# A change to a kernel

A Trainium2 kernel in Tile. Each change is traced through the code before it is run; then its result is given, and at the end why.

## The inputs

From the reference program:

~~~python
D_MODEL = 1024
BATCH = 1
SEQ = 1024
DEPTH = 1
HEAD_DIM = D_MODEL // 16
ATTN_HEADS = 6
ATTN_WIDTH = ATTN_HEADS * HEAD_DIM
ATTN_PATTERNS = ((128, 1), (512, 4), (2048, 16))
HEADS_PER_PATTERN = ATTN_HEADS // len(ATTN_PATTERNS)
CONV_GROUPS = 4
CONV_WIDTH = CONV_GROUPS * HEAD_DIM
CONV_TAPS = 31
LRU_HEADS = 6
LRU_WIDTH = LRU_HEADS * HEAD_DIM
LRU_CONV_TAPS = 4
LRU_C = 8.0
MIX_WIDTH = ATTN_WIDTH + CONV_WIDTH + LRU_WIDTH
D_FF = 4 * D_MODEL
RMS_EPS = 1e-6
LN_EPS = 1e-5
Q0 = 0
K0 = Q0 + ATTN_WIDTH
V0 = K0 + ATTN_WIDTH
CA0 = V0 + ATTN_WIDTH
CG0 = CA0 + CONV_WIDTH
LG0 = CG0 + CONV_WIDTH
LX0 = LG0 + LRU_WIDTH
IN_COLS = LX0 + LRU_WIDTH
DEPTH_2 = 2
N_META = 16
POOL_WIDTH = D_MODEL // 2
POOL_WINDOWS = (2, 4, 8, 16)
POOL_GROUPS = len(POOL_WINDOWS)
POOL_GROUP_DIM = POOL_WIDTH // POOL_GROUPS
N_HEADS = 8
QK_NOPE_DIM = 64
QK_ROPE_DIM = 32
QK_HEAD_DIM = QK_NOPE_DIM + QK_ROPE_DIM
V_HEAD_DIM = 64
MLA_WIDTH = N_HEADS * V_HEAD_DIM
KV_LORA_RANK = 256
def setup_inputs(seed=0):
    out = dict(first_inputs(seed))
    for name, value in second_inputs(seed + 1).items():
        if name != "x":
            out[name + "_2"] = value
    return out
def setup_inputs(seed=0):
    import zlib
    import numpy as np
    out = dict(_drawn_inputs(seed))
    spreads = {}
    factors = {'norm1_g': 5.015,
     'conv_dw_b': 4.877,
     'conv_ln_g': 7.251,
     'conv_ln_b': 8.0,
     'lru_ba': 8.0,
     'lru_bx': 8.0,
     'norm2_g': 3.235,
     'final_g': 2.85,
     'meta_tokens_2': 4.621,
     'norm_gain_2': 8.0,
     'pool_scale_2': 8.0,
     'q_a_norm_gain_2': 8.0,
     'kv_a_norm_gain_2': 8.0,
     'w_q_b_2': 2.707,
     'q_norm_gain_2': 8.0,
     'k_norm_gain_2': 8.0}
    for name, (base, spread) in spreads.items():
        noise = np.random.default_rng([zlib.crc32(name.encode()), seed]).standard_normal(out[name].shape)
        drawn = base * np.exp(spread * noise) if base else spread * noise
        out[name] = __import__('jax').numpy.asarray(drawn.astype(out[name].dtype))
    for name, factor in factors.items():
        out[name] = (out[name] * factor).astype(out[name].dtype)
    return out
~~~

## The kernel

This version passes the check below. Parts that the changes do not touch are left out, as marked.

~~~python
import math
from types import SimpleNamespace
from contextlib import ExitStack
import numpy as np
import concourse.bass as bass
import concourse.tile as tile
from concourse import mybir
from concourse._compat import with_exitstack
F32 = mybir.dt.float32
F32R = mybir.dt.float32r
BF = mybir.dt.bfloat16
I32 = mybir.dt.int32
AF = mybir.ActivationFunctionType
OP = mybir.AluOpType
AX = mybir.AxisListType.X
P = 128
S = 1024
D = 1024
NM = 16
L2 = S + NM
# ... lines 21 to 28 left out
COLS = [("n1", 8), ("n2", 8), ("fg", 8), ("ng0", 8), ("ng1", 8),
# ... lines 30 to 33 left out
        ("bo", 6), ("bp", 6), ("invf", 1), ("sgn", 1)]
# ... lines 35 to 40 left out
def f(t):
    return t.bitcast(F32)
class B:
    def __init__(self, ctx, tc, ins, out, debug=None):
# ... lines 45 to 50 left out
        self.cp = E(tc.tile_pool(name="cst", bufs=1))
        self.wp = E(tc.tile_pool(name="w", bufs=3))
        self.up = E(tc.tile_pool(name="u", bufs=NU))
        self.sp = E(tc.tile_pool(name="s", bufs=NS))
        self.ddp = E(tc.tile_pool(name="d", bufs=ND))
        self.tp = E(tc.tile_pool(name="t", bufs=2))
        self.pp = E(tc.tile_pool(name="ps", bufs=5, space=bass.MemoryType.PSUM))
# ... lines 58 to 66 left out
    def u(self, name, shape=(P, L2), dt=F32):
        return self.up.tile(list(shape), dt, name=self.nm(name), tag="u")
    def ur(self, name, shape=(P, L2)):
        return self.u(name, shape, F32R)
    def s(self, name, shape=(P, 512), dt=F32):
        return self.sp.tile(list(shape), dt, name=self.nm(name), tag="s")
    def sr(self, name, shape=(P, 512)):
        return self.s(name, shape, F32R)
    def c(self, name, shape, dt=F32):
        return self.cp.tile(list(shape), dt, name=name)
    def tiny(self, name, shape=(P, 16), dt=F32):
        n = int(np.prod(shape[1:]))
        tag, bufs = ("t16", 16) if n <= 16 else (("t88", 6) if n <= 88 else ("t225", 1))
        return self.tp.tile(list(shape), dt, name=self.nm(name), tag=tag, bufs=bufs)
    def vt(self, name, shape=(P, NT2, 65), dt=F32R):
        return self.up.tile(list(shape), dt, name=self.nm(name), tag="v", bufs=4)
    def mmb(self, name="mm", shape=(P, 512)):
        return self.pp.tile(list(shape), F32, name=self.nm(name), tag="mm", bufs=NMM)
    def axb(self, name="ax", shape=(P, 512)):
        return self.pp.tile(list(shape), F32, name=self.nm(name), tag="ax", bufs=8 - NMM)
    def col(self, name, j=0):
        return self.cols[:, COFF[name] + j:COFF[name] + j + 1]
    def w(self, src, width=1024, hi_eng=None):
        nc = self.nc
        with self.tc.high_priority(offset=self.woff):
# ... lines 92 to 97 left out
            self.loe.tensor_tensor(lo[:, :width], raw[:, :width], f(hi[:, :width]), op=OP.subtract)
        return hi, lo
    def mm3(self, ps, terms, first=True, last=True):
# ... lines 101 to 106 left out
    def projm(self, wh, wl, wk, xh, xl, chunks):
        pss = []
        for c0, n in chunks:
# ... lines 110 to 112 left out
            pss.append(ps)
        return pss
    def proj(self, wh, wl, wk, xh, xl, chunks, evac):
        for ci, (c0, n) in enumerate(chunks):
# ... lines 117 to 119 left out
            evac(ci, c0, n, ps[:, :n])
# ... lines 121 to 129 left out
    def projk(self, wh, wl, wk, xh, xl, chunks, evac):
        pss = self.projkm(wh, wl, wk, xh, xl, chunks)
        for ci, (ps, (c0, n)) in enumerate(zip(pss, chunks)):
            evac(ci, c0, n, ps[:, :n])
    def pump(self, n):
        wait = []
        while n > 0 and len(wait) < len(self.bg):
# ... lines 137 to 140 left out
            elif v == YD:
                wait.append(g)
# ... lines 143 to 148 left out
    def gsplit(self, hi, lo, src, gcol):
        nc = self.nc
        nc.scalar.activation(hi, src, AF.Copy, scale=gcol)
        nc.vector.scalar_tensor_tensor(lo, src, gcol, f(hi), op0=OP.mult, op1=OP.subtract)
# ... lines 153 to 162 left out
    def softplus_neg(self, out, lam, n):
# ... lines 164 to 172 left out
        ts(k, k, MG, None, op0=OP.subtract)
# ... lines 174 to 196 left out
        ps = self.axb("cs")
        for j, (c0, n) in enumerate(tiles):
# ... lines 199 to 207 left out
    def bcast(self, dst, colt, tiles, pin=False):
        nc = self.nc
        g = 4
        for b in range(0, len(tiles), g):
# ... lines 212 to 219 left out
            wd = part[-1][0] + part[-1][1] - base
            nc.scalar.activation(dst[:, base:base + wd], ps[:, :wd], AF.Copy)
    def consts(self):
# ... lines 223 to 229 left out
        self.zb = self.c("zb", (1, 512), BF)
        nc.vector.memset(self.zb, 0.0)
        self.zs = self.c("zs", (P, L2))
    def consts2(self):
        nc = self.nc
        self.ident = self.c("ident", (P, P))
        nc.sync.dma_start(self.ident, self.i["cst"][:, 0:P])
        self.idb = self.c("idb", (P, P), BF)
        nc.vector.tensor_copy(self.idb, self.ident)
        mkf = self.u("mkf", (P, 384))
        nc.sync.dma_start(mkf, self.i["mask"])
        self.mk = self.c("mk", (P, 3, P), BF)
        nc.vector.tensor_copy(self.mk, mkf.rearrange("p (a b) -> p a b", a=3))
    T1 = [(128 * j, 128) for j in range(8)]
    T2 = [(128 * j, 128) for j in range(8)] + [(1024, 16)]
    def block1(self):
        nc, tc = self.nc, self.tc
        col = self.col
        with ExitStack() as c1:
            self.c1p = c1.enter_context(tc.tile_pool(name="c1", bufs=1, reuse_waits="tile"))
            self._block1()
    def _block1(self):
# ... lines 252 to 259 left out
        def wload(m, parts):
# ... lines 261 to 263 left out
            w0.append((hi, lo))
            wd = 1024 // parts
            for q in range(parts):
                c = slice(wd * q, wd * q + wd)
# ... lines 268 to 270 left out
                nc.vector.tensor_tensor(lo[:, c], raw[:, c], f(hi[:, c]), op=OP.subtract)
                yield 2
        def xload(k, parts):
            x = self.u("x")
            h, l = self.ur("xh"), self.ur("xl")
            xh.append(h)
            xl.append(l)
# ... lines 278 to 324 left out
        st = self.tiny("st")
        nc.vector.tensor_scalar(st[:, :8], cs[:, :8], 1.0 / D, 1e-6, op0=OP.mult, op1=OP.add)
        inv = self.tiny("inv")
        self.rsqrt(inv[:, :8], st[:, :8], 8, "r")
# ... lines 329 to 335 left out
        for ct in range(2):
            sg = self.u("sg")
            def ev_g(ci, c0, n, ps, sg=sg):
                scaled(sg[:, c0:c0 + n], ps, c0, n)
                nc.scalar.activation(sg[:, c0:c0 + n], sg[:, c0:c0 + n], AF.Sigmoid)
            def ev_a(ci, c0, n, ps, ct=ct, sg=sg):
# ... lines 342 to 365 left out
        self.bg.append(conv_bg(0))
        self.bg.append(conv_bg(1))
# ... lines 368 to 376 left out
        def ln_bg():
# ... lines 378 to 381 left out
            st = self.tiny("st")
            nc.vector.tensor_scalar(st[:, :8], cs[:, :8], 1.0 / 256, None, op0=OP.mult)
            mub = self.u("mub")
            yield YD
            self.bcast(mub, st, self.T1, pin=PIN)
            yield 1.2
            q0, q1 = self.u("q"), self.u("q")
            for ct, q in ((0, q0), (1, q1)):
                nc.vector.tensor_tensor(cv[ct][:, :S], cv[ct][:, :S], mub[:, :S], op=OP.subtract)
                nc.scalar.activation(q[:, :S], cv[ct][:, :S], AF.Square)
                yield 1.2
            nc.vector.tensor_tensor(q0[:, :S], q0[:, :S], q1[:, :S], op=OP.add)
            yield YD
            cs = self.colsum(q0, self.T1, pin=PIN)
            st = self.tiny("st")
            nc.vector.tensor_scalar(st[:, :8], cs[:, :8], 1.0 / 256, 1e-5, op0=OP.mult, op1=OP.add)
            inv = self.tiny("inv")
            yield 1.2
            self.rsqrt(inv[:, :8], st[:, :8], 8, "r")
# ... lines 401 to 459 left out
        for i in range(3):
            for kind, lst, m0 in (("lx", lx, 16), ("lg", lg, 13)):
                wh, wl = self.w(win[m0 + i])
                t = self.u(kind)
                lst.append(t)
                def ev(ci, c0, n, ps, t=t):
                    scaled(t[:, c0:c0 + n], ps, c0, n)
                self.proj(wh, wl, wk, xh, xl, CH1, ev)
            self.bg.append(lru_bg(i))
            if i == 0:
                self.bg.append(ln_bg())
        X2 = []
        ghi = {}
        def mix_in(k):
            t = self.d("mx")
            nc.sync.dma_start(t[:, :S], mixd[k])
            h, l = self.ur("mh"), self.ur("ml")
            nc.vector.tensor_copy(h[:, :S], t[:, :S])
            nc.vector.tensor_tensor(l[:, :S], t[:, :S], f(h[:, :S]), op=OP.subtract)
            ghi[k] = (h, l)
        def wa_gen():
            for m in range(8):
# ... lines 482 to 484 left out
                X2.append(x)
                wh, wl = self.w(self.i["w_out_a"][m], 640)
                for c in CH1:
                    def ev(ci, c0, n, ps, x=x, xs=xs):
# ... lines 489 to 511 left out
        for m in range(8):
# ... lines 513 to 516 left out
            def ev(ci, c0, n, ps, x=x):
# ... lines 518 to 520 left out
            h, l = self.ur("xh"), self.ur("xl")
            for c0, n in CH1:
                self.gsplit(h[:, c0:c0 + n], l[:, c0:c0 + n], x[:, c0:c0 + n], col("n2", m))
            xh.append(h)
            xl.append(l)
# ... lines 526 to 534 left out
        def up(b, j, pss=None):
# ... lines 536 to 539 left out
            else:
                h, l = self.ur("fh"), self.ur("fl")
            fft[b, j] = (h, l)
            def ev(ci, c0, n, ps):
# ... lines 544 to 547 left out
                nc.vector.tensor_tensor(l[:, c0:c0 + n], t, f(h[:, c0:c0 + n]), op=OP.subtract)
            if pss is None:
                self.proj(wh, wl, wk, xh, xl, CH1, ev)
            else:
                for ci, (c0, n) in enumerate(CH1):
                    ev(ci, c0, n, pss[ci])
        def tail(bs):
            ks = [(b, j) for b in bs for j in range(KB)]
            for m in range(8):
                wh, wl = self.w(self.i["w_tail"][m], 768)
                x = X2[m]
                def ev(ci, c0, n, ps, x=x):
# ... lines 560 to 562 left out
        def down(b):
            for m in range(8):
# ... lines 565 to 568 left out
                def ev(ci, c0, n, ps, x=x):
# ... lines 570 to 573 left out
        for j in range(2):
            wh, wl = self.w(self.i["w_up"][j])
            first.append((self.projm if j else self.projkm)(wh, wl, wk, xh, xl, CH1))
        cs = self.colsum(acc, self.T1)
        st = self.tiny("st")
        nc.vector.tensor_scalar(st[:, :8], cs[:, :8], 1.0 / D, 1e-6, op0=OP.mult, op1=OP.add)
        inv = self.tiny("inv")
        self.rsqrt(inv[:, :8], st[:, :8], 8, "r")
# ... lines 582 to 595 left out
    def attn1(self, xh, xl, wk, win, scaled, hook):
# ... lines 597 to 599 left out
        bm = self.c1p.tile([P, 6, 256], BF, name="bm")
        nc.sync.dma_start(bmf[0][:, :768], self.i["cst"][:, 256:256 + 768])
        nc.sync.dma_start(bmf[1][:, :768], self.i["cst"][:, 256 + 768:256 + 1536])
        idb = self.idb
# ... lines 604 to 607 left out
        nc.sync.dma_start(self_f, self.i["sel1"])
        nc.vector.tensor_copy(selr, self_f)
        e2 = self.c1p.tile([97, P], F32R, name="e2")
        e2f = self.s("e2f", (97, P))
        nc.sync.dma_start(e2f, self.i["e2"])
        nc.vector.tensor_copy(e2, e2f)
# ... lines 614 to 616 left out
        def mxg(g, d):
            mx = self.tiny("mx", (P, 16))
            yield YD
            for j in range(2):
# ... lines 621 to 623 left out
                for b in range(0, 8, per):
                    ps = self.axb("mxp")
                    pw = ps.rearrange("p (a w) -> p a w", a=per)
                    sk = self.has_prev(g, b)
                    for a in range(per):
# ... lines 629 to 634 left out
                        nc.tensor.matmul(pw[:, a, o0:W], idb, bm[:, 2 * g + j, 256 - (W - o0):256],
                                         start=False, stop=True)
                    if per == 4 or (sk and self.has_prev(g, b + 1)):
                        nc.vector.tensor_reduce(mx[:, 8 * j + b:8 * j + b + per], pw, axis=AX, op=OP.max)
                    else:
                        for a in range(per):
                            o0 = 0 if self.has_prev(g, b + a) else 128
                            nc.vector.tensor_reduce(mx[:, 8 * j + b + a:8 * j + b + a + 1], pw[:, a, o0:W], axis=AX, op=OP.max)
# ... lines 643 to 652 left out
            if g == 0:
                Mts.append(mr)
# ... lines 655 to 660 left out
        def shg():
            Mt = Mts[0]
            for g, (wnd, d) in enumerate(PATTERNS):
                qp = self.u("qp", (2, S))
                nc.sync.dma_start(qp, self.i["qp"][:, g, :])
                row = self.u("row", (2, S))
                sh = self.ur("sh", (66, S))
# ... lines 668 to 670 left out
                nc.vector.scalar_tensor_tensor(row.rearrange("p (r l) -> p r l", r=d), Mt.rearrange("p (l r) -> p r l", r=d), -1.0,
                                               qp.rearrange("p (r l) -> p r l", r=d), op0=OP.mult, op1=OP.subtract)
# ... lines 673 to 675 left out
                nc.vector.tensor_tensor(sh[64:66, :], row, f(sh[0:2, :]), op=OP.subtract)
# ... lines 677 to 681 left out
        for kind, g in [("q", 0), ("k", 0), ("q", 1), ("k", 1), ("q", 2), ("k", 2), ("v", 0), ("v", 1), ("v", 2)]:
            d = PATTERNS[g][1]
            if True:
# ... lines 685 to 689 left out
                def ev(ci, c0, n, ps, t=t, d=d, pv=pv):
# ... lines 691 to 693 left out
                if kind != "v":
                    h, l = self.ur(kind + "h"), self.ur(kind + "l")
                    for c0 in (0, 512):
                        nc.scalar.activation(h[:, c0:c0 + 512], t[:, c0:c0 + 512], AF.Copy)
                        nc.vector.tensor_tensor(l[:, c0:c0 + 512], t[:, c0:c0 + 512], f(h[:, c0:c0 + 512]), op=OP.subtract)
                    (QH if kind == "q" else KH)[g] = h
                    (QL if kind == "q" else KL)[g] = l
                else:
                    h, l = self.ur("vh", (P, 8, 2, 65)), self.ur("vl", (P, 8, 2, 65))
                    nc.vector.memset(f(h[:, :, :, 64:65]), 1.0)
                    nc.vector.memset(f(l[:, :, :, 64:65]), 0.0)
                    for b in range(2):
# ... lines 706 to 710 left out
                        nc.vector.tensor_tensor(l[:, 4 * b:4 * b + 4, :, 0:64], pvw, f(h[:, 4 * b:4 * b + 4, :, 0:64]), op=OP.subtract)
                    VH[g], VL[g] = h, l
                if kind == "k":
                    mg = mxg(g, d)
                    mgs.append(mg)
                    if g == 2:
                        mgs.append(shg())
# ... lines 718 to 728 left out
        self.rh1 = self.ur("rh", (97, S))
        nc.gpsimd.memset(f(self.rh1), 0.0)
        self.e2 = e2
        steps = [(g, j, b) for g in range(3) for j in range(2) for b in range(0, 8, 2 if g < 2 else 4)]
        state = {}
        def s_part(g, j, b):
# ... lines 735 to 737 left out
            ps = self.axb("st")
# ... lines 739 to 743 left out
            for a in range(per):
# ... lines 745 to 747 left out
                ksl = slice(128 * kt, 128 * kt + 128)
# ... lines 749 to 751 left out
                nc.tensor.matmul(out, KH[g][R, ksl], qv(QH[g], R), start=True, stop=False)
                nc.tensor.matmul(out, KH[g][R, ksl], qv(QL[g], R), start=False, stop=False)
                nc.tensor.matmul(out, KL[g][R, ksl], qv(QH[g], R), start=False, stop=False)
                nc.tensor.matmul(out, sel, qv(SH[g], slice(0, 66)), start=False, stop=False)
                mo = 2 if g == 2 else 0
                nc.tensor.matmul(out, idb, self.mk[:, mo:mo + nq, :], start=False, stop=True)
            p = self.s("p")
            ph, pl = self.sr("ph"), self.sr("pl")
            wd = 512
            if per == 2:
                wd = 256 + 128 * sum(nx)
                assert nx in ([True, True], [True, False])
                nc.scalar.activation(p[:, 0:256], ps[:, 0:256], AF.Exp, scale=0.125, bias=col("bo", 2 * g + j))
                nc.scalar.activation(p[:, 256:wd], ps[:, 256:wd], AF.Exp, scale=0.125, bias=col("bp", 2 * g + j))
            else:
                nc.scalar.activation(p, ps, AF.Exp, scale=0.125, bias=col("bo", 2 * g + j))
            nc.vector.tensor_copy(ph[:, :wd], p[:, :wd])
            nc.vector.tensor_tensor(pl[:, :wd], p[:, :wd], f(ph[:, :wd]), op=OP.subtract)
            return ph, pl, nx, per
        def o_part(stp, sp):
# ... lines 772 to 775 left out
            if b == 0:
                if j == 0:
                    self.yatt.append(self.u("ya"))
# ... lines 779 to 818 left out
        for stp in steps:
            pend.append((stp, s_part(*stp)))
# ... lines 821 to 825 left out
    def attn1_end(self, ghi, wa):
# ... lines 827 to 832 left out
        rlh, rll = self.tiny("rlh", (P, 16), F32R), self.tiny("rll", (P, 16), F32R)
        nc.vector.tensor_copy(rlh, rl)
        nc.vector.tensor_tensor(rll, rl, f(rlh), op=OP.subtract)
        rh = self.rh1
        for q, t in ((0, rlh), (64, rll)):
            for j in range(2):
                nc.sync.dma_start(f(rh[q + 32 * j:q + 32 * j + 1, :]).rearrange("o (a b) -> o a b", a=64), f(t[64 * j:64 * j + 64, :]))
        for _ in range(NWA):
            next(wa)
        hl = [(self.ur("mh"), self.ur("ml")) for _ in range(3)]
        for c0, n in CH1:
            ps = self.axb("rb")
            self.tc.keep_in_program_order(nc.tensor.matmul(ps, self.e2, rh[:, c0:c0 + n], start=True, stop=True))
            for g in range(3):
# ... lines 847 to 850 left out
                nc.vector.tensor_tensor(l[:, c0:c0 + n], y[:, c0:c0 + n], f(h[:, c0:c0 + n]), op=OP.subtract)
# ... lines 852 to 859 left out
    def d(self, name, shape=(P, L2), dt=F32):
        return self.ddp.tile(list(shape), dt, name=self.nm(name), tag="d")
    def b2_prep(self):
# ... lines 863 to 865 left out
        self.qnd = [dp.tile([4, P, L2], F32, name=f"qnd{l}") for l in range(2)]
        self.qrd = [dp.tile([2, P, L2], F32, name=f"qrd{l}") for l in range(2)]
        self.kd = [dp.tile([4, P, L2], F32, name=f"kd{l}") for l in range(2)]
        self.krd = [dp.tile([32, L2], F32, name=f"krd{l}") for l in range(2)]
        self.vd = [dp.tile([NT2, P, 512], F32, name=f"vd{l}") for l in range(2)]
        self.td = [dp.tile([4, P, L2], F32, name=f"td{l}") for l in range(2)]
        self.zd = [dp.tile([4, P, L2], F32, name=f"zd{l}") for l in range(2)]
        self.gpd = [dp.tile([8, P, L2], F32, name=f"gpd{l}") for l in range(2)]
        self.gmd = [dp.tile([8, P, L2], F32, name=f"gmd{l}") for l in range(2)]
        self.od = [dp.tile([4, P, L2], F32, name=f"od{l}") for l in range(2)]
        self.hd = [dp.tile([8, P, L2], F32, name=f"hd{l}") for l in range(2)]
        self.csd = dp.tile([2, P, L2], F32, name="csd")
        pi_ = self.u("posi", dt=I32)
        nc.sync.dma_start(pi_, self.i["pos"].to_broadcast([P, L2]))
# ... lines 880 to 885 left out
        ts(k, k, MG, None, op0=OP.subtract)
        C1 = 6.28125
        C2 = float(np.float32(np.round((2 * math.pi - C1) * 2.0 ** 21) / 2.0 ** 21))
# ... lines 889 to 892 left out
        PI = float(np.float32(3.1415925))
# ... lines 894 to 907 left out
    def b2_first(self, m, x):
        nc = self.nc
        col = self.col
        h, l = self.ur("xh"), self.ur("xl")
        for c0, n in CH1:
            self.gsplit(h[:, NM + c0:NM + c0 + n], l[:, NM + c0:NM + c0 + n], x[:, c0:c0 + n], self.fgng[:, m:m + 1])
        self.gsplit(h[:, 0:NM], l[:, 0:NM], self.meta[:, m, :], col("ng0", m))
        self.xg[0].append(h)
        self.xg[1].append(l)
# ... lines 917 to 928 left out
    def b2_hres(self, X2):
# ... lines 930 to 932 left out
        st = self.tiny("st")
        nc.vector.tensor_scalar(st[:, :9], cs1[:, :9], 1.0 / D, 1e-6, op0=OP.mult, op1=OP.add)
        inv1 = self.tiny("inv1")
        self.rsqrt(inv1[:, :9], st[:, :9], 9, "r")
# ... lines 937 to 956 left out
        self.bg.append(hres_bg())
        self.rate = 1
    def layer(self, l):
# ... lines 960 to 980 left out
        def lat(m0, cnt, gname, name, n, CC=CHF):
# ... lines 982 to 985 left out
            for m in range(cnt):
                wh, wl = self.w(win[m0 + m])
                h, lo = self.ur(name + "h"), self.ur(name + "l")
                def ev(ci, c0, nn, ps):
# ... lines 990 to 997 left out
                hs.append(h)
                ls.append(lo)
# ... lines 1000 to 1008 left out
        def rope(t, cs, q0=0):
            cos, sin = cs
            b = self.d("rsw")
            tv = t[:, q0:].rearrange("(h o r) c -> h o r c", h=4, o=2)
            bv = b[:, q0:].rearrange("(h o r) c -> h o r c", h=4, o=2)
# ... lines 1014 to 1016 left out
            def turn(dst):
                nc.vector.tensor_tensor(t[:, q0:], t[:, q0:], cos[:, q0:], op=OP.mult)
                nc.vector.tensor_tensor(b[:, q0:], b[:, q0:], sin[:, q0:], op=OP.mult)
                nc.vector.tensor_tensor(t[:, q0:], t[:, q0:], b[:, q0:], op=OP.add)
                nc.sync.dma_start(dst[:, q0:], t[:dst.shape[0], q0:])
# ... lines 1022 to 1024 left out
        class HS:
            def __init__(h, total, CC):
                h.ps, h.total, h.CC, h.pend, h.seen = None, total, CC, [], {}
            def chunk(h, b, c0, n, ps):
                t = self.s("sq")
                nc.scalar.activation(t[:, :n], ps, AF.Square)
                qh, sq = self.sr("sqh"), self.sr("sql")
                nc.vector.tensor_copy(qh[:, :n], t[:, :n])
                nc.vector.tensor_tensor(sq[:, :n], t[:, :n], f(qh[:, :n]), op=OP.subtract)
                h.pend.append((b, c0, n, qh, sq))
            def add(h, keep):
                if h.ps is None:
                    h.ps = [self.axb("hs") for _ in h.CC]
                while len(h.pend) > keep:
                    b, c0, n, qh, sq = h.pend.pop(0)
# ... lines 1040 to 1042 left out
                    nc.tensor.matmul(ps[0:9, :n], self.bo[:, b, :], qh[:, :n], start=i == 0, stop=False)
                    nc.tensor.matmul(ps[0:9, :n], self.bo[:, b, :], sq[:, :n], start=False, stop=i == h.total - 1)
            def done(h):
                st = self.tiny("kst", (P, NT2, 9))
                nc.gpsimd.memset(st, 1.0)
                rw = self.u("rw", (9, L2))
# ... lines 1049 to 1055 left out
                nc.vector.tensor_copy(st[:, 0:8, :], pt[:, :72].rearrange("p (a b) -> p a b", b=9))
                nc.vector.tensor_copy(st[:NM, 8:9, :], pt[:NM, 72:81].rearrange("p (a b) -> p a b", b=9))
                return st
        hs = HS(5, CHF)
        def ev_kr(ci, c0, n, ps):
# ... lines 1061 to 1066 left out
        for m in range(4):
            t = self.d("kn")
            def ev(ci, c0, n, ps):
                nc.scalar.activation(t[:, c0:c0 + n], ps, AF.Copy, scale=col(f"kn{l}"))
# ... lines 1071 to 1080 left out
        def headinv(st, a, out, extra):
# ... lines 1082 to 1084 left out
            nc.vector.tensor_tensor(ss, st[:, :, 0:8], bc8(a2), op=OP.mult)
            zc = self.zc
            if extra:
                z2 = self.tiny("z2")
                nc.vector.tensor_tensor(z2[:, :9], zc[:, :9], zc[:, :9], op=OP.mult)
                nc.vector.tensor_tensor(z2[:, :9].rearrange("p (a o) -> p a o", o=1), z2[:, :9].rearrange("p (a o) -> p a o", o=1),
                                        st[:, :, 8:9], op=OP.mult)
# ... lines 1092 to 1101 left out
        for j, (c0, n) in enumerate(T2):
# ... lines 1103 to 1112 left out
        def silu_gate(m, dst):
            wh, wl = self.w(win[m])
            t = self.d("gt")
            def ev(ci, c0, n, ps):
# ... lines 1117 to 1124 left out
        th, tl, mp = [], [], {}
        def fill():
            for dst, m0 in ((self.gpd[l], 21), (self.gmd[l], 29)):
                for m in range(8):
                    wh, wl = self.w(win[m0 + m])
                    t = self.d("gt")
                    for c0, n in CM:
                        ps = self.mmb()
                        for k in range(8):
                            self.mm3(ps[:, :n], [(wh[:, wk(k)], wl[:, wk(k)], xh[k][:, c0:c0 + n], xl[k][:, c0:c0 + n])],
                                     first=k == 0, last=k == 7)
                            if k == 7:
                                nc.vector.tensor_tensor(t[:, c0:c0 + n], ps[:, :n], zs[:, c0:c0 + n], op=OP.mult)
                                if c0 + n == L2:
                                    nc.sync.dma_start(dst[m][:, M0:], t[:, M0:])
                            yield
            for g in range(4):
                t = self.d("tr")
                nc.sync.dma_start(t[:, M0:], self.td[l][g][:, M0:])
                h, lo = self.ur("th"), self.ur("tl")
                nc.vector.tensor_copy(h[:, M0:], t[:, M0:])
                nc.vector.tensor_tensor(lo[:, M0:], t[:, M0:], f(h[:, M0:]), op=OP.subtract)
                th.append(h)
                tl.append(lo)
            for m in range(8):
# ... lines 1150 to 1155 left out
                y = mp[m] = self.u("mp")
# ... lines 1157 to 1167 left out
        pw = self.s("pw")
        nc.sync.dma_start(pw, self.i[f"pw_{l}"])
        pwh = self.ur("pwh", (P, 1024))
        nc.scalar.activation(pwh[:, 0:512], pw, AF.Copy)
        nc.vector.tensor_tensor(pwh[:, 512:1024], pw, f(pwh[:, 0:512]), op=OP.subtract)
        for m in range(1, 4):
            silu_gate(17 + m, self.zd[l][m])
        hs = HS(6, CM)
        cs = trig()
        turn = None
        for m in (4, 5, 0, 1, 2, 3):
            wh, wl = self.w(self.i[f"wq_{l}"][m], 768)
            t = self.d("qn")
            def ev(ci, c0, n, ps):
                nc.scalar.activation(t[:, c0:c0 + n], ps, AF.Copy, scale=col(f"qr{l}" if m >= 4 else f"qn{l}"))
                hs.add(2)
                hs.chunk(m, c0, n, ps)
            self.proj(wh, wl, wk, cqh, cql, CM, ev)
            if turn:
                turn[0](turn[1])
                turn = None
            if m >= 4:
# ... lines 1190 to 1197 stand in the diff
            hs.add(0)
            if HSD & 2:
                yield YD
            headinv(hs.done(), aq, 16, False)
            for _ in range(HS2):
                yield YD
            for g in range(3):
                ps = self.axb("fr")
                part = T2[4 * g:4 * g + 4]
                for q, (c0, n) in enumerate(part):
                    nc.tensor.transpose(ps[0:25, 128 * q:128 * q + n], FR[:n, 4 * g + q, :], self.ident[:n, :n])
# ... lines 1209 to 1215 stand in the diff
            yield from qstats()
            yield from att.prep(0)
        self.bg.append(pre())
        self.rate = RATE2
        pgs = []
        def pg(g, srch, srcl, sz):
            for c0, n in CM:
                ps = self.axb("pg")
                self.mm3(ps[:, :n], [(pwh[:, 128 * g:128 * g + 128], pwh[:, 512 + 128 * g:640 + 128 * g], srch[:, c0:c0 + n], srcl[:, c0:c0 + n])])
                nc.vector.scalar_tensor_tensor(sz[:, c0:c0 + n], ps[:, :n], col(f"ps{l}", g), sz[:, c0:c0 + n], op0=OP.mult, op1=OP.mult)
            nc.sync.dma_start(self.td[l][g][:, M0:], sz[:, M0:])
        for g in (3, 2, 1, 0):
            wh, wl = self.w(win[9 + g])
            uu = self.u("up")
            def ev(ci, c0, n, ps):
                nc.vector.tensor_tensor(uu[:, c0:c0 + n], ps, zs[:, c0:c0 + n], op=OP.mult)
            self.proj(wh, wl, wk, xh, xl, CHF, ev)
            src = uu
            for e in range(g + 1):
                sh = 1 << e
                dst = self.u("ws")
                nc.vector.tensor_tensor(dst[:, sh:], src[:, sh:], src[:, :L2 - sh], op=OP.add)
# ... lines 1238 to 1240 left out
            nc.vector.tensor_tensor(src[:, 0:16], src[:, 0:16], self.icnt[:, g, :], op=OP.mult)
            nc.vector.scalar_tensor_tensor(src, src, 1.0 / w, uu, op0=OP.mult, op1=OP.subtract)
            srch, srcl = self.ur("psh"), self.ur("psl")
            nc.scalar.activation(srch[:, M0:], src[:, M0:], AF.Copy)
            nc.vector.tensor_tensor(srcl[:, M0:], src[:, M0:], f(srch[:, M0:]), op=OP.subtract)
            sz = silu_gate(13 + g, None)
            pgs.append((g, srch, srcl, sz))
# ... lines 1248 to 1259 left out
        for m in range(8):
# ... lines 1261 to 1266 left out
            h, lo = self.ur("gh"), self.ur("gl")
            gh.append(h)
            gl.append(lo)
            y = mp[m]
            def ev(ci, c0, n, ps, t=t, y=y, h=h, lo=lo):
# ... lines 1272 to 1276 left out
                late.append(lambda: nc.vector.tensor_tensor(lo[:, c0:c0 + n], y[:, c0:c0 + n], f(h[:, c0:c0 + n]), op=OP.subtract))
# ... lines 1278 to 1282 left out
        for m in range(8):
# ... lines 1284 to 1286 left out
            def ev(ci, c0, n, ps):
# ... lines 1288 to 1292 left out
            else:
                nc.sync.dma_start(self.hd[1][m], x)
                h, lo = self.ur("xh"), self.ur("xl")
                for c0, n in CM:
                    self.gsplit(h[:, c0:c0 + n], lo[:, c0:c0 + n], x[:, c0:c0 + n], col("ng1", m))
                nxh.append(h)
                nxl.append(lo)
                q = acc if m == 0 else self.u("sq")
                nc.scalar.activation(q, x, AF.Square)
                if m:
                    nc.vector.tensor_tensor(acc, acc, q, op=OP.add)
        if not last:
            def chain():
                cs = self.colsum(acc, T2)
                st = self.tiny("st")
                nc.vector.tensor_scalar(st[:, :9], cs[:, :9], 1.0 / D, 1e-6, op0=OP.mult, op1=OP.add)
                self.zc = self.tiny("zc")
                self.rsqrt(self.zc[:, :9], st[:, :9], 9, "r")
                self.bcast(zs, self.zc, T2)
            self.chain = chain
            self.xg = (nxh, nxl)
    def rlgrp(self, l, h0, h1):
        nc = self.nc
        M0 = NM if l == 1 else 0
        nl = (L2 - M0) // 16
        R = slice(16 * h0, 16 * h1)
        rl = self.tiny("rl", (P, 65))
        nc.vector.reciprocal(rl[R, :nl], self.lcol[R, :nl])
        rlh = self.tiny("rlh", (P, 65), F32R)
        rll = self.tiny("rll", (P, 65), F32R)
# ... lines 1323 to 1329 stand in the diff
        nc = self.nc
        M0 = NM if l == 1 else 0
        CM = CHM if l == 1 else CHF
        if m < 3:
            o = self.d("o")
            nc.sync.dma_start(o[:, M0:], self.od[l][m][:, M0:])
        else:
            o = self.olast
        h, lo = self.ur("oh"), self.ur("ol")
        self.oh.append(h)
        self.ol.append(lo)
        prev = None
        for c0, n in CM:
            ps = self.mmb("rb")
            nc.tensor.matmul(ps[:, :n], self.ep[:, m, :], self.rh[:, c0:c0 + n], start=True, stop=True)
            nc.vector.tensor_tensor(o[:, c0:c0 + n], ps[:, :n], o[:, c0:c0 + n], op=OP.mult)
            nc.scalar.activation(h[:, c0:c0 + n], o[:, c0:c0 + n], AF.Copy)
            if prev:
                nc.vector.tensor_tensor(lo[:, prev], o[:, prev], f(h[:, prev]), op=OP.subtract)
            prev = slice(c0, c0 + n)
            yield
        nc.vector.tensor_tensor(lo[:, prev], o[:, prev], f(h[:, prev]), op=OP.subtract)
    def attn2(self, l, fr, fill):
        nc = self.nc
        last = l == 1
        CQ = CHM if last else CHA
        Q0 = NM if last else 0
        QT = [(16 + 128 * j, 128) for j in range(8)] if last else self.T2
        T2 = self.T2
        SC = 1.0 / math.sqrt(96.0)
# ... lines 1360 to 1367 stand in the diff
            h2, h4 = 64 * (hd % 2), 32 * (hd % 4)
            nc.sync.dma_start(kf[0:64, :], self.kd[l][hd // 2][h2:h2 + 64, :])
            nc.sync.dma_start(kf[64:96, :], self.krd[l])
            nc.sync.dma_start(qf[0:64, Q0:], self.qnd[l][hd // 2][h2:h2 + 64, Q0:])
            nc.sync.dma_start(qf[64:96, Q0:], self.qrd[l][hd // 4][h4:h4 + 32, Q0:])
            qh, ql = self.ur("qh", (97, L2)), self.ur("ql", (96, L2))
            kh, kl = self.ur("kh", (97, L2)), self.ur("kl", (96, L2))
            HT[hd] = (qh, ql, kh, kl)
            vf = self.d("vf", (P, NT2, 64))
            nc.sync.dma_start(vf[:, 0:8, :], self.vd[l][0:8, :, 64 * hd:64 * hd + 64].rearrange("j p c -> p j c"))
            nc.sync.dma_start(vf[:NM, 8, :], self.vd[l][8, :NM, 64 * hd:64 * hd + 64])
            vh, vl = self.vt("vh"), self.vt("vl")
            VT[hd] = (vh, vl)
            nc.gpsimd.memset(f(vh[:, :, 64:65]), 1.0)
            nc.gpsimd.memset(f(vl[:, :, 64:65]), 0.0)
            for src, h, lo, e, CC in ((kf, kh, kl, hd, CHF), (qf, qh, ql, 8 + hd, CQ)):
                for c0, n in CC:
                    ps = self.mmb("fp")
                    R = src.shape[0]
                    nc.tensor.matmul(ps[0:R, :n], self.esel[:, e, 0:R], fr[:, c0:c0 + n], start=True, stop=True)
                    nc.vector.tensor_tensor(src[:, c0:c0 + n], ps[0:R, :n], src[:, c0:c0 + n], op=OP.mult)
                    nc.scalar.activation(h[0:R, c0:c0 + n], src[:, c0:c0 + n], AF.Copy)
                    nc.vector.tensor_tensor(lo[:, c0:c0 + n], src[0:96, c0:c0 + n], f(h[0:96, c0:c0 + n]), op=OP.subtract)
                    yield
            for p_, j in ((P, slice(0, 8)), (NM, slice(8, 9))):
                nc.scalar.activation(vh[:p_, j, 0:64], vf[:p_, j, :], AF.Copy)
                nc.vector.tensor_tensor(vl[:p_, j, 0:64], vf[:p_, j, :], f(vh[:p_, j, 0:64]), op=OP.subtract)
            mxp = self.tiny("mxp", (P, NT2, 3))
            nc.gpsimd.memset(mxp, -3.0e38)
            for i, (q0, n) in enumerate(QT):
                ke = q0 + n
                for ci, k0 in enumerate(range(0, ke, 512)):
                    k1 = min(ke, k0 + 512)
# ... lines 1401 to 1410 stand in the diff
            yield
            yield
            yield
            ps = self.mmb("mt")
            nq = len(QT)
            nc.tensor.transpose(ps[:nq, :P], mx[:, :nq], self.ident)
            mt = self.s("mt", (NT2, P), F32R)
            nc.scalar.activation(mt[:nq, :], ps[:nq, :P], AF.Copy)
            nc.sync.dma_start(f(qh[96:97, Q0:Q0 + 1024]).rearrange("o (t c) -> o t c", t=8), f(mt[0:8, :]))
            if not last:
                nc.sync.dma_start(f(qh[96:97, 1024:1040]), f(mt[8:9, 0:16]))
            yield
        steps = []
        for hd in range(8):
            for c0, n in CQ:
                js = [j for j in range(NT2) if 128 * j < c0 + n]
                for j in js:
                    steps.append((hd, c0, n, j, j == js[-1]))
        per = len(steps) // 8
        nmx = sum((q0 + n + 511) // 512 for q0, n in QT)
        state = {}
        def s_part(hd, c0, n, j, lastj):
            qh, ql, kh, kl = HT[hd]
            c1 = c0 + n
            kn = T2[j][1]
            s0 = max(c0, 128 * j)
            w = c1 - s0
            ksl = slice(128 * j, 128 * j + kn)
            st = self.axb("st")
            d1 = min(c1, 128 * j + kn)
# ... lines 1441 to 1454 stand in the diff
                else:
                    nc.vector.tensor_copy(ph[:kn, :w], p[:kn, :w])
                nc.vector.tensor_tensor(pl[:kn, :w], p[:kn, :w], f(ph[:kn, :w]), op=OP.subtract)
                return (ph, pl, kn, s0, w)
            return mms, evac, w
        def o_part(step, sp):
            hd, c0, n, j, lastj = step
            ph, pl, kn, s0, w = sp
            if j == 0:
                state["ob"] = self.mmb("ob")
                if c0 == CQ[0][0]:
                    state["osb"] = self.d("osb", (65, L2))
                    state["z"] = self.u("zt", (64, L2))
                    nc.sync.dma_start(state["z"][:, Q0:], self.zd[l][hd // 2][64 * (hd % 2):64 * (hd % 2) + 64, Q0:])
            ob, osb = state["ob"], state["osb"]
            vh, vl = VT[hd][0][:kn, j, :], VT[hd][1][:kn, j, :]
            o = ob[0:65, s0 - c0:n]
            mms = [lambda: nc.tensor.matmul(o, vh, ph[:kn, :w], start=j == 0, stop=False),
                   lambda: nc.tensor.matmul(o, vl, ph[:kn, :w], start=False, stop=False),
                   lambda: nc.tensor.matmul(o, vh, pl[:kn, :w], start=False, stop=lastj)]
            def post():
                if not lastj:
# ... lines 1477 to 1479 left out
                if c0 + n == L2:
# ... lines 1481 to 1486 left out
                    nc.sync.dma_start(self.lcol[16 * hd:16 * hd + 16, :(L2 - Q0) // 16], osb[64:65, Q0:].rearrange("o (a b) -> o a b", a=16))
            return mms, post
        def run():
# ... lines 1490 to 1496 left out
            for i, stp in enumerate(steps):
# ... lines 1498 to 1510 left out
                pend.append((stp, evac()))
# ... lines 1512 to 1535 left out
            for t in pend:
                next(fill, 0)
                next(fill, 0)
                om, post = o_part(*t)
                for x in om:
                    x()
                post()
            self.rlgrp(l, 6, 8)
            yield from fill
        CQ0 = CHM if last else CHF
        return SimpleNamespace(prep=prep, run=run)
    def block2(self):
        nc = self.nc
        with ExitStack() as c2:
            self.c2p = c2.enter_context(self.tc.tile_pool(name="c2", bufs=1, reuse_waits="tile"))
            self.icnt = self.c2p.tile([P, 4, 16], F32, name="icnt")
            nc.sync.dma_start(self.icnt, self.i["icnt"].rearrange("p (a b) -> p a b", a=4))
            self.b2_consts()
            for l in range(2):
                self.layer(l)
    def b2_consts(self):
        nc = self.nc
        self.bo = self.c2p.tile(list((P, 7, 9)), F32R, name="bo")
# ... lines 1559 to 1573 stand in the diff
def _tiles(w, mt, kt, mw=128):
    return np.ascontiguousarray(w.reshape(kt, 128, mt, mw).transpose(2, 1, 0, 3)).reshape(mt, 128, kt * mw)
def _consts():
    a = np.arange(128)
    cst = np.zeros((128, 256 + 1536), np.float32)
    cst[:, 0:128] = np.eye(128)
    sw = (a // 32) * 32 + (a % 32 + 16) % 32
    cst[sw, 128 + a] = 1.0
    qi = a[:, None]
    kj = a[None, :]
    qp = np.zeros((2, 3, S), np.float32)
    for g, (_, d) in enumerate(PATTERNS):
        for j in range(2):
            sd = SLOPES[2 * g + j] * d
            prev = np.where(kj >= qi, -8.0 * sd * (qi + 128 - kj), NEG)
            ok = kj <= qi
            if g == 2:
                ok = ok & (kj // 64 == qi // 64)
            own = np.where(ok, -8.0 * sd * (qi - kj), NEG)
            o = 256 + 256 * (2 * g + j)
            cst[:, o:o + 128] = prev
            cst[:, o + 128:o + 256] = own
            qp[j, g] = 8.0 * sd * (np.arange(S) % 128)
    sel1 = np.zeros((66, 256), np.float32)
    for j in range(2):
        sel1[j, 128 * j:128 * j + 128] = 1.0
        sel1[64 + j, 128 * j:128 * j + 128] = 1.0
    e2 = np.zeros((97, 128), np.float32)
    e2[0, :64] = 1.0
    e2[32, 64:] = 1.0
    e2[64:97] = e2[0:33]
    mask = np.zeros((128, 3, 128), np.float32)
    mask[:, 0] = np.where(kj >= qi, 0.0, NEG)
    mask[:, 1] = np.where(kj <= qi, 0.0, NEG)
    mask[:, 2] = np.where((kj >= qi) & (kj // 64 == qi // 64), 0.0, NEG)
    bo = np.zeros((128, 6, 9), np.float32)
    for m in range(4):
        bo[:64, m, 2 * m] = 1.0
        bo[64:, m, 2 * m + 1] = 1.0
    for i in range(4):
        bo[32 * i:32 * i + 32, 4, i] = 1.0
        bo[32 * i:32 * i + 32, 5, 4 + i] = 1.0
# ... lines 1616 to 1640 stand in the diff
    A["w_in"] = _tiles(x["w_in"][0], 19, 8)
    wo = x["w_out"][0]
    A["w_out_a"] = _tiles(np.concatenate([wo[640:], wo[384:640]], 0), 8, 5)
    A["w_out_b"] = np.ascontiguousarray(_tiles(wo[:384], 8, 3).reshape(4, 2, 128, 384).transpose(0, 2, 1, 3)).reshape(4, 128, 768)
    A["w_up"] = _tiles(x["w_up"][0], 32, 8)
    wd = x["w_down"][0].reshape(32 // KB, KB, 128, KB, 8 // KB, 128)
    A["w_down"] = np.ascontiguousarray(wd.transpose(0, 3, 2, 4, 1, 5)).reshape(32, 128, 1024)
    A["w_tail"] = _tiles(x["w_down"][0][26 * 128:], 8, 6)
    lw = np.zeros((128, 768), np.float32)
    for q, nm in enumerate(("lru_wa", "lru_wx")):
        for h in range(6):
            i, r = h // 2, 64 * (h % 2)
            lw[r:r + 64, 384 * q + 128 * i + r:384 * q + 128 * i + r + 64] = x[nm][0, h]
    A["lru_w"] = lw
    c = np.zeros((128, NCOL), np.float32)
    def put(name, v, j=0):
        v = np.asarray(v).reshape(-1, 128)
        c[:, COFF[name] + j:COFF[name] + j + v.shape[0]] = v.T
    put("n1", x["norm1_g"][0])
    put("n2", x["norm2_g"][0])
    put("fg", x["final_g"])
    put("cw", x["conv_dw_w"][0])
    put("cb", x["conv_dw_b"][0])
# ... lines 1664 to 1679 left out
    for n in range(6):
        sd = SLOPES[n] * PATTERNS[n // 2][1]
        put("bo", sd * a, n)
        put("bp", sd * (a - 128), n)
    put("invf", np.tile(np.float32(10000.0) ** (-np.arange(16, dtype=np.float32) / 16), 8))
    put("sgn", np.tile(np.repeat(np.float32([-1, 1]), 16), 4))
    A["cols"] = c
    A["onerow"] = np.ones((1, L2), np.float32)
    A["pos"] = np.concatenate([np.arange(NM, dtype=np.int32) - NM, x["positions_2"][0].astype(np.int32)])[None]
    A["metaT"] = np.ascontiguousarray(x["meta_tokens_2"].T.reshape(8, 128, NM).transpose(1, 0, 2)).reshape(128, 8 * NM)
    for l in range(2):
# ... lines 1691 to 1693 left out
        A[f"w_in2_{l}"] = _tiles(np.concatenate([ck, np.tile(kr, (1, 4)), cq, up, zp, zm, gp, gm], 1), 37, 8)
        wkv = x["w_kv_b_2"][l].reshape(256, 8, 128)
        wk = _tiles(np.ascontiguousarray(wkv[:, :, :64]).reshape(256, 512), 4, 2)
        A[f"wk_{l}"] = np.ascontiguousarray(wk.transpose(1, 0, 2)).reshape(128, 1024)
        A[f"wv_{l}"] = np.ascontiguousarray(np.ascontiguousarray(wkv[:, :, 64:]).reshape(2, 128, 512).transpose(1, 0, 2)).reshape(128, 1024)
        wq = x["w_q_b_2"][l].reshape(768, 8, 96)
        A[f"wq_{l}"] = _tiles(np.concatenate([wq[:, :, :64].reshape(768, 512), wq[:, :, 64:].reshape(768, 256)], 1), 6, 6)
        A[f"pw_{l}"] = np.ascontiguousarray(x["pool_w_group_2"][l].transpose(1, 0, 2)).reshape(128, 512)
        for nm, key in (("pu", "pool_w_up_2"), ("mu", "mla_w_up_2")):
            t = _tiles(x[key][l], 8, 4).reshape(4, 2, 128, 512)
            A[f"{nm}_{l}"] = np.ascontiguousarray(t.transpose(0, 2, 1, 3)).reshape(4, 128, 1024)
# ... lines 1705 to 1713 left out
def kernel(**inputs):
# ... lines 1715 to 1731 left out
    got = np.asarray(r.results[0]["out_0_dram"]).reshape(D, S)
    return np.ascontiguousarray(got.T)[None]
~~~

## The check

Each version is built for the chip and then run in the instruction-level simulator with its race detector on. The run must end, and the outputs must be finite and agree with the reference within bounds. A version can fail by a data race, a semaphore race, a deadlock, NaN or inf, wrong values, a read of memory that it has not written, or a refusal by the build. The simulator fills memory that was never written with NaN and refuses most reads of bytes that still belong to an earlier tile. Tile gives a tile its slot at its first write; tiles of one tag take their slots in the order in which the code first writes them, while other ready work may be reordered; a deadlock over slots is found when the kernel is built. The race detector takes semaphore waits and drains, with what follows from them, as order. Queue order serves between TensorE's matmuls and transposes, except in the row-tile case below; on another engine it does not order a compute instruction's write after an earlier compute instruction's read, whatever the distance. It also counts as data races, when nothing orders them, two engines on one PSUM bank and 32-partition quadrant, reads included; two matmuls from different row tiles of one tiling mode into one bank and quadrant; and two Pool instructions in which different Q7 cores both read or both write the same 16 partitions, the cores being counted from each operand's start partition. A wait on an engine's compute instruction covers its earlier compute instructions. Most reads of SBUF or PSUM bytes last written under another tensor's name are refused, padding included.

## Change 1, to the kernel above

~~~diff
--- before.py
+++ after.py
@@ -1190,8 +1190,8 @@
                 turn = (rope(t, cs, M0), self.qrd[l][m - 4])
             else:
                 nc.sync.dma_start(self.qnd[l][m][:, M0:], t[:, M0:])
-        fr = self.ur("frh", (57, L2))
-        nc.gpsimd.memset(f(fr[0:57, :]), 0.0)
+        fr = self.ur("frh", (89, L2))
+        nc.gpsimd.memset(f(fr[0:89, :]), 0.0)
         def qstats():
             if HSD & 1:
                 yield YD
@@ -1209,7 +1209,7 @@
                 c0 = part[0][0]
                 wd = part[-1][0] + part[-1][1] - c0
                 nc.scalar.activation(fr[0:25, c0:c0 + wd], ps[0:25, :wd], AF.Copy)
-                nc.vector.tensor_tensor(fr[32:57, c0:c0 + wd], ps[0:25, :wd], f(fr[0:25, c0:c0 + wd]), op=OP.subtract)
+                nc.vector.tensor_tensor(fr[64:89, c0:c0 + wd], ps[0:25, :wd], f(fr[0:25, c0:c0 + wd]), op=OP.subtract)
             yield YD
         att = self.attn2(l, fr, fill())
         def pre():
@@ -1323,7 +1323,7 @@
         nc.vector.tensor_copy(rlh[R, :nl], rl[R, :nl])
         nc.vector.tensor_tensor(rll[R, :nl], rl[R, :nl], f(rlh[R, :nl]), op=OP.subtract)
         rh = self.rh
-        for q, t in ((0, rlh), (32, rll)):
+        for q, t in ((0, rlh), (64, rll)):
             for h in range(h0, h1):
                 nc.sync.dma_start(f(rh[q + h:q + h + 1, M0:]).rearrange("o (a b) -> o a b", a=16), f(t[16 * h:16 * h + 16, :nl]))
     def om_pair(self, l, m):
@@ -1360,8 +1360,8 @@
         HT, VT = {}, {}
         self.lcol = self.tiny("lcol", (P, 65))
         self.oh, self.ol = [], []
-        self.rh = self.ur("rh", (40, L2))
-        nc.gpsimd.memset(f(self.rh[0:40, :]), 0.0)
+        self.rh = self.ur("rh", (72, L2))
+        nc.gpsimd.memset(f(self.rh[0:72, :]), 0.0)
         def prep(hd):
             qf, kf = self.d("qf", (96, L2)), self.d("kf", (97, L2))
             nc.sync.dma_start(kf[96:97, :], self.i["onerow"])
@@ -1401,10 +1401,13 @@
                     ps = self.mmb("mx")
                     dg = max(k0, q0)
                     has = dg < k1
-                    nc.tensor.matmul(ps[:n, :k1 - k0], qh[0:96, q0:q0 + n], kh[0:96, k0:k1], start=True, stop=not has)
+                    nc.tensor.matmul(ps[:n, :k1 - k0], qh[0:96, q0:q0 + n], kh[0:96, k0:k1], start=True, stop=True)
                     if has:
-                        nc.tensor.matmul(ps[:n, dg - k0:k1 - k0], self.idb[:n, :n], self.mk[:n, 1, dg - q0:k1 - q0], start=False, stop=True)
-                    nc.vector.tensor_reduce(mxp[:n, i, ci:ci + 1], ps[:n, :k1 - k0], axis=AX, op=OP.max)
+                        z0 = 512 + k0 - q0
+                        nc.vector.tensor_tensor_reduce(ps[:n, :k1 - k0], ps[:n, :k1 - k0], self.mz[:n, z0:z0 + k1 - k0], 1.0, -3.0e38,
+                                                       OP.add, OP.max, mxp[:n, i, ci:ci + 1])
+                    else:
+                        nc.vector.tensor_reduce(mxp[:n, i, ci:ci + 1], ps[:n, :k1 - k0], axis=AX, op=OP.max)
                     yield
             mx = self.tiny("mx2", (P, NT2))
             nc.vector.tensor_reduce(mx, mxp, axis=AX, op=OP.max, negate=True)
@@ -1441,14 +1444,13 @@
             diag = d1 > s0 and s0 < 128 * j + kn
             mms = [lambda: nc.tensor.matmul(st[:kn, :w], kh[0:97, ksl], qh[0:97, s0:c1], start=True, stop=False),
                    lambda: nc.tensor.matmul(st[:kn, :w], kh[0:96, ksl], ql[0:96, s0:c1], start=False, stop=False),
-                   lambda: nc.tensor.matmul(st[:kn, :w], kl[0:96, ksl], qh[0:96, s0:c1], start=False, stop=not diag)]
-            if diag:
-                mms.append(lambda: nc.tensor.matmul(st[:kn, 0:d1 - s0], self.idb[:kn, :kn], self.mk[:kn, 0, s0 - 128 * j:d1 - 128 * j],
-                                                    start=False, stop=True))
+                   lambda: nc.tensor.matmul(st[:kn, :w], kl[0:96, ksl], qh[0:96, s0:c1], start=False, stop=True)]
             def evac():
                 p = self.s("p")
                 ph, pl = self.sr("ph"), self.sr("pl")
                 nc.scalar.activation(p[:kn, :w], st[:kn, :w], AF.Exp, scale=SC)
+                if diag:
+                    nc.vector.tensor_tensor(p[:kn, 0:d1 - s0], p[:kn, 0:d1 - s0], self.mp[:kn, s0 - 128 * j:d1 - 128 * j], op=OP.min)
                 state["i"] = i = state.get("i", -1) + 1
                 if i % PHD < PHA:
                     nc.scalar.activation(ph[:kn, :w], p[:kn, :w], AF.Copy)
@@ -1559,15 +1561,21 @@
         bof = self.tiny("bof", (P, 63))
         nc.sync.dma_start(bof, self.i["bo"])
         nc.vector.tensor_copy(self.bo, bof.rearrange("p (a b) -> p a b", a=7))
-        self.esel = self.c2p.tile(list((57, 16, 97)), F32R, name="esel")
-        ef = self.u("ef", (57, 1024))
+        self.esel = self.c2p.tile(list((89, 16, 97)), F32R, name="esel")
+        ef = self.u("ef", (89, 1024))
         nc.sync.dma_start(ef[:, :776], self.i["esel"][:, 0:776])
         nc.vector.tensor_copy(self.esel[:, 0:8, :], ef[:, :776].rearrange("p (a b) -> p a b", a=8))
-        ef = self.u("ef", (57, 1024))
+        ef = self.u("ef", (89, 1024))
         nc.sync.dma_start(ef[:, :776], self.i["esel"][:, 776:1552])
         nc.vector.tensor_copy(self.esel[:, 8:16, :], ef[:, :776].rearrange("p (a b) -> p a b", a=8))
-        self.ep = self.c2p.tile(list((40, 4, P)), F32R, name="ep")
-        ef = self.u("ef", (40, 512))
+        self.mz = self.c2p.tile([P, 768], BF, name="mz")
+        nc.gpsimd.memset(self.mz[:, 0:512], 0.0)
+        zf = self.u("zf", (P, 256))
+        nc.sync.dma_start(zf, self.i["cap"])
+        nc.vector.tensor_copy(self.mz[:, 512:768], zf)
+        self.mp = self.mz[:, 640:768]
+        self.ep = self.c2p.tile(list((72, 4, P)), F32R, name="ep")
+        ef = self.u("ef", (72, 512))
         nc.sync.dma_start(ef, self.i["ep"])
         nc.vector.tensor_copy(self.ep, ef.rearrange("p (a b) -> p a b", a=4))
 _PARAMS = dict(PHD=5, PHA=4, LAG1=2, RATE1=60, LAG=3, KB=2, RATE2=5, FPC=5, PTL=2, PSL=0, HS2=3, HSD=1, OMQ=3, FSP=2, WP0=4, NWA=3, PIN=1, YD=999, WOF0=20, YLP=0, RLQ=10, NU=30, NS=10, ND=6, NMM=5, WOFF=150, NWR=2, NWH=2)
@@ -1616,25 +1624,26 @@
     bk = np.zeros((128, 9), np.float32)
     bk[:32, 8] = 1.0
     bo = np.concatenate([bo, bk[:, None]], 1)
-    esel = np.zeros((57, 16, 97), np.float32)
+    esel = np.zeros((89, 16, 97), np.float32)
     for h in range(8):
         esel[h, h, :64] = 1.0
         esel[8 + h, h, 64:96] = 1.0
         esel[24, h, 96] = 1.0
         esel[16 + h, 8 + h, :96] = 1.0
-    esel[32:56] = esel[0:24]
-    ep = np.zeros((40, 4, 128), np.float32)
+    esel[64:88] = esel[0:24]
+    ep = np.zeros((72, 4, 128), np.float32)
     for m in range(4):
         ep[2 * m, m, :64] = 1.0
         ep[2 * m + 1, m, 64:] = 1.0
-    ep[32:40] = ep[0:8]
+    ep[64:72] = ep[0:8]
     ic = np.ones((4, 16), np.float32)
     for g in range(4):
         w = 2 << g
         cnt = np.minimum(np.arange(1, 17), w).astype(np.float32)
         ic[g] = np.float32(w) / cnt
     icnt = np.tile(ic.reshape(1, 64), (128, 1))
-    return dict(bo=bo.reshape(128, 63), esel=esel.reshape(57, 1552), ep=ep.reshape(40, 512), icnt=icnt, cst=cst, qp=qp, sel1=sel1, e2=e2, mask=mask.reshape(128, 384))
+    cap = np.concatenate([mask[:, 1], np.where(kj >= qi, 3.0e38, 0.0).astype(np.float32)], 1)
+    return dict(cap=cap, bo=bo.reshape(128, 63), esel=esel.reshape(89, 1552), ep=ep.reshape(72, 512), icnt=icnt, cst=cst, qp=qp, sel1=sel1, e2=e2, mask=mask.reshape(128, 384))
 def _layout(x):
     A = {}
     A["xT"] = np.ascontiguousarray(x["x"][0].T).reshape(8, 128, S)
~~~

### Trace

1. The hunks, in order:
- `fr` grows from 57 to 89 rows (tag u). Its memset follows.
- The low half of `fr` moves from rows 32:57 to 64:89.
- In `rlgrp`, the low rows of `rh` move from offset 32 to 64.
- `self.rh` grows from 40 to 72 rows, memset included.
- In `prep`, the mask matmul into the `mx` bank (tag mm) goes. A `tensor_tensor_reduce` on VectorE replaces it for diagonal chunks, reading `self.mz`.
- In `s_part`, the mask matmul into the `st` bank (tag ax) goes. A VectorE `min` on `p` with `self.mp` replaces it.
- In `b2_consts`, `esel` is 89 rows and `ep` 72. New are `mz` [P,768] BF in pool c2, `zf` (tag u) and the view `mp`.
- On the host, `esel` and `ep` are re-laid and the input `cap` is added.

2. Rows of `fr`. `ps[0:25]` is split into `fr[0:25]` and `fr[64:89]`. Do contraction rows match? `esel[64:88] = esel[0:24]` pairs row 64+r with row r. Row 88 holds the low part of row 24 and meets a zero weight; the old row 56 did too, since `esel[32:56]` stopped before it. Rows 25 to 63 are zeroed by `memset(f(fr[0:89, :]), 0.0)`, so no NaN meets a zero weight. The matmul has K=89 on both sides. The subtract takes one PSUM input and one SBUF input and starts its output at partition 64, a quadrant start.

3. Rows of `rh`. The DMAs write `rh[q + h]` with q in 0, 64 and h to 7, so rows 0..7 and 64..71 of 72. `ep[64:72] = ep[0:8]` agrees. Rows 8..63 are zeroed by the Pool memset; the DMAs overlap its rows, and that WAW dependency is tracked by tile. `ef` is (72, 512), equal to `ep.reshape(72, 512)`. Likewise `esel.reshape(89, 1552)` fits two reads of 776.

4. Bounds of the `mz` slice. With `z0 = 512 + k0 - q0`, column z0+(k-k0) is 512+(k-q0).
- Layer 0, i=0: q0=0, k1=128, z0=512, slice 512:640, the causal block.
- i=3: q0=384, k0=0, k1=512, z0=128, slice 128:640; 384 zeros and then the mask.
- i=4: q0=512; chunk k0=0 has dg=512, not below k1=512, so it takes the plain reduce. Chunk 512 uses 512:640.
- i=8: q0=1024, n=16, k1=1040, slice 512:528.
- Layer 1, q0=400, ke=528: chunk 0 gives z0=112, slice 112:624, offsets up to 111. Chunk 512 gives z0=624, slice 624:640, offsets 112..127.

Every slice stays in 0:640 and off `mp`. `cap[:, 0:128]` is `mask[:, 1]`, `kj <= qi`, with the query on the partition, as before.

5. The reduce instruction. Input 0 is PSUM fp32, input 1 is SBUF bf16, and the output is PSUM fp32 in place. The Trainium skill allows VectorE one PSUM tensor input and 4-byte PSUM writes; both hold. The accumulator goes to `mxp` in SBUF, memset to -3.0e38 before. Scale 1.0 and start -3.0e38 are neutral for add then max. The skill has no page on the builder's argument order, so that remains a small risk.

6. Does a VectorE write in the `mx` bank disturb accumulation? The next user of the slot starts with `start=True`, which overwrites. The remaining matmul has `start=True, stop=True`, and the reduce depends on its output, so TensorE and VectorE are ordered on the bank. On the removed side, only the wait of the idb matmul goes; the reduce now waits on the score matmul itself.

7. Mask in `s_part`. Partition is key, column is query. `mp = mz[:, 640:768]` is 3.0e38 where `kj >= qi` and 0 elsewhere.
- j=0, c0=0: s0=0, d1=128, slice 0:128.
- Layer 1, c0=16: s0=16, slice 16:128 on `p[:, 0:112]`.
- A chunk from 528 with j=4: s0=528, slice 16:128.
- j=8: kn=16, slice 0:16.

Allowed values are about 1 or less, so `min` keeps them. Forbidden ones become 0, since exp is non-negative. bf16 represents 3.0e38 as finite. `min` comes before both the `ph` copy and the `pl` subtract in `evac`, so both see the masked values.

8. Can the exponential overflow before `min`? Row 96 of `qh` subtracts the maximum over allowed keys only. Query 0 of layer 0 has one allowed key, and 127 forbidden ones now pass through `AF.Exp` unmasked. With gains of q and k both times 8.0, and base values near 1 (the draw is not printed), scores reach a spread of about 64, and a forbidden one could exceed the allowed maximum by more than 88, giving inf in `p`. `min(inf, 0)` is 0 and not NaN, unlike a product, so `ph`, `pl` and the output stay finite. Whether an intermediate inf alone stops the run is not settled by the printed lines, which ask for finite outputs.

9. Writers of `mz`. Pool writes 0:512, and VectorE writes 512:768 from `zf`, itself filled by DMA from `cap` (128x256). Both are in `b2_consts`, before `layer`, and both come under the name `mz`; `mp` is a view of it. `zf` is released after one copy, and the `ef` tiles around it are equally transient, so no slot cycle arises. The Pool memset operand starts at partition 0.

10. Space and engine order. `esel`, `ep`, `fr` and `rh` grow only in partitions, costing no bytes per partition. `mz` adds 1536 bytes in c2. Pool tags and constants are partly left out, so no total can be formed. For the added `min`, ScalarE's exp writes `p` and then VectorE updates it; the following read, on either engine, depends on that update through the tile history.

11. Weighing. Indices, mask orientation, zero rows and writers all close. The riskiest new access is the unmasked exponential into `p`; `op=OP.min` against 0 closes it for outputs, while an inf on the way remains the chief doubt, followed by the tight SBUF and the reduce call's signature. The forecast is a pass, held with moderate confidence.

Verdict before the run: it passes the check (chance of passing: 64 in 100).

### Result

The version produced NaN or inf.

~~~text
NonfiniteError: dt.float32@st1685_11265_set:[[512, 128], [1, 384]]_acted has 43 nonfinite elements, 0.08748372395833334%
~~~

## Trying a fix

Step 8 found this: `AF.Exp` runs on unmasked scores. `st` is its input, `acted` its result, 128 partitions by 384 columns. The 43 nonfinite elements are 0.0875% of 49152. A later `min` cannot help; the cap must reach `st` before the exponential.

~~~diff
--- before.py
+++ after.py
@@ -1449,7 +1449,7 @@
                 p = self.s("p")
                 ph, pl = self.sr("ph"), self.sr("pl")
+                if diag:
+                    nc.vector.tensor_tensor(st[:kn, 0:d1 - s0], st[:kn, 0:d1 - s0], self.mp[:kn, s0 - 128 * j:d1 - 128 * j], op=OP.min)
                 nc.scalar.activation(p[:kn, :w], st[:kn, :w], AF.Exp, scale=SC)
-                if diag:
-                    nc.vector.tensor_tensor(p[:kn, 0:d1 - s0], p[:kn, 0:d1 - s0], self.mp[:kn, s0 - 128 * j:d1 - 128 * j], op=OP.min)
                 state["i"] = i = state.get("i", -1) + 1
                 if i % PHD < PHA:
@@ -1643,5 +1643,5 @@
         ic[g] = np.float32(w) / cnt
     icnt = np.tile(ic.reshape(1, 64), (128, 1))
-    cap = np.concatenate([mask[:, 1], np.where(kj >= qi, 3.0e38, 0.0).astype(np.float32)], 1)
+    cap = np.concatenate([mask[:, 1], np.where(kj >= qi, 3.0e38, NEG).astype(np.float32)], 1)
     return dict(cap=cap, bo=bo.reshape(128, 63), esel=esel.reshape(89, 1552), ep=ep.reshape(72, 512), icnt=icnt, cst=cst, qp=qp, sel1=sel1, e2=e2, mask=mask.reshape(128, 384))
 def _layout(x):
~~~

Forbidden scores are capped at `NEG` in `st`, so their exponential is likely 0, as with the old mask; allowed scores meet 3.0e38 and stay. The cap adds a VectorE write in the PSUM bank between the matmuls and ScalarE, which Tile orders. It has one PSUM input, an fp32 output and no new space. The chief remaining risk is a later fault that the stop hid. Chance of passing: 87 in 100.

The patched version passed the check.

The run confirms that capping `st` before `AF.Exp` cures the fault, and that the `mx` reduce and the new row layouts pass with it; the patched version was not run on a chip. The mask stays off TensorE. Given up is the `min` in SBUF: on diagonal chunks VectorE now writes `st`'s PSUM bank, and the exponential waits for it. "cannot help" holds for the stop only: that `min` already repaired the values. The line that sets `NEG` is left out, so that capped scores add nothing that matters rests on the passing run, not on a printed value.

## Why change 1 failed

The deciding rule is the checker's: a nonfinite activation result stops the run, as the message shows, even where a later instruction would replace it. Before the change the `self.idb` matmul added `NEG` inside `st`, so the exponential never saw a bare forbidden score.

On a chip, not run: whether the overflow comes back as inf or as a large finite value, `min` against 0 gives 0, so by arithmetic only the checker objects.

The trace in hindsight. Step 8 reached the right place and named the mechanism, but left the deciding question open: "Whether an intermediate inf alone stops the run is not settled by the printed lines, which ask for finite outputs." The check asks for finite outputs but also lists "NaN or inf" as a failure of its own, without limiting it to outputs; the message shows that an intermediate result counts. Step 11 kept the intermediate inf as its chief doubt, let `op=OP.min` close the matter for outputs alone, and still forecast a pass.

Step 8 had the size in hand. The factors for `q_norm_gain_2` and `k_norm_gain_2` are 8.0 each. With base gains near 1, which is assumed because the draw is not printed, scaled scores spread by about 64. An excess of 88.7 over an early query's few allowed keys is then likely, not remote.

The remaining doubts of steps 5, 10 and 11, the `tensor_tensor_reduce` argument order and SBUF space, were unfounded. That call and the 768-column `mz` stand unchanged in the patched version. The slices in steps 4 and 7 recount correctly.

To carry over. When a causal mask moves from before an exp to after it, bound the unmasked argument against 88.7, given that the subtracted maximum covers allowed keys only. A later `min` repairs the value but not a finiteness check on the exp result.
